# A change to a kernel

A Trainium2 kernel in Tile. Each change is traced through the code before it is run; then its result is given, and at the end why.

## The inputs

From the reference program:

~~~python
D_MODEL = 1024
BATCH = 1
SEQ = 2048
DEPTH = 1
CONV_CH = 512
CONV_WIDTH = 31
N_HEADS = 8
N_KV_HEADS = 2
HEAD_DIM = 64
WINDOW = 128
ATTN_BLOCK = 128
N_GROUPS = 4
EXPERTS_PER_GROUP = 8
N_EXPERTS = N_GROUPS * EXPERTS_PER_GROUP
EXPERT_TOP_K = 2
D_FF_EXPERT = 512
MOE_BLOCK = 128
NORM_EPS = 1e-6
Q_DIM = N_HEADS * HEAD_DIM
KV_DIM = N_KV_HEADS * HEAD_DIM
IN_COLS = 2 * CONV_CH + Q_DIM + 2 * KV_DIM + 2 * D_MODEL
kernel_name = "hybrid_conv_swa_sink_alibi_hiermoe"
_drawn_inputs = setup_inputs
def setup_inputs(seed: int = 0) -> dict:
    key = jax.random.key(seed)
    ks = jax.random.split(key, 24)
    f32 = jnp.float32
    def nrm(k, shape, scale):
        return jax.random.normal(k, shape, f32) * scale
    L = DEPTH
    return {
        "x": jax.random.normal(ks[0], (BATCH, SEQ, D_MODEL), f32),
        "g_mix": 1.0 + nrm(ks[1], (L, D_MODEL), 0.02),
        "w_in": nrm(ks[2], (L, D_MODEL, IN_COLS), D_MODEL ** -0.5),
        "w_dw": nrm(ks[3], (L, CONV_WIDTH, 1, CONV_CH), CONV_WIDTH ** -0.5),
        "b_dw": nrm(ks[4], (L, CONV_CH), 0.02),
        "ln_conv_g": 1.0 + nrm(ks[5], (L, CONV_CH), 0.02),
        "ln_conv_b": nrm(ks[6], (L, CONV_CH), 0.02),
        "sinks": nrm(ks[7], (L, N_HEADS), 0.5),
        "w_conv_out": nrm(ks[8], (L, CONV_CH, D_MODEL), CONV_CH ** -0.5),
        "w_attn_out": nrm(ks[9], (L, Q_DIM, D_MODEL), Q_DIM ** -0.5),
        "w_out": nrm(ks[10], (L, D_MODEL, D_MODEL), D_MODEL ** -0.5),
        "g_ffn": 1.0 + nrm(ks[11], (L, D_MODEL), 0.02),
        "w_group": nrm(ks[12], (L, D_MODEL, N_GROUPS), D_MODEL ** -0.5),
        "b_group": nrm(ks[13], (L, N_GROUPS), 0.01),
        "w_expert": nrm(ks[14], (L, D_MODEL, N_EXPERTS), D_MODEL ** -0.5),
        "b_expert": nrm(ks[15], (L, N_EXPERTS), 0.01),
        "w_gate": nrm(ks[16], (L, N_EXPERTS, D_MODEL, D_FF_EXPERT), D_MODEL ** -0.5),
        "w_up": nrm(ks[17], (L, N_EXPERTS, D_MODEL, D_FF_EXPERT), D_MODEL ** -0.5),
        "w_down": nrm(ks[18], (L, N_EXPERTS, D_FF_EXPERT, D_MODEL), D_FF_EXPERT ** -0.5),
        "g_final": 1.0 + nrm(ks[19], (D_MODEL,), 0.02),
    }
def setup_inputs(seed=0):
    import zlib
    import numpy as np
    out = dict(_drawn_inputs(seed))
    spreads = {}
    factors = {'g_mix': 3.146,
     'ln_conv_g': 10.199,
     'ln_conv_b': 11.262,
     'sinks': 37.742,
     'b_group': 24.378,
     'b_expert': 18.337,
     'g_final': 8.059,
     'b_dw': 6.489,
     'g_ffn': 4.526}
    for name, (base, spread) in spreads.items():
        noise = np.random.default_rng([zlib.crc32(name.encode()), seed]).standard_normal(out[name].shape)
        drawn = base * np.exp(spread * noise) if base else spread * noise
        out[name] = __import__('jax').numpy.asarray(drawn.astype(out[name].dtype))
    for name, factor in factors.items():
        out[name] = (out[name] * factor).astype(out[name].dtype)
    return out
~~~

## The kernel

This version passes the check below. Parts that the changes do not touch are left out, as marked.

~~~python
from contextlib import ExitStack
import concourse.bass as bass
import concourse.tile as tile
from concourse import mybir
from concourse._compat import with_exitstack
from concourse.masks import make_identity
F32 = mybir.dt.float32
F32R = mybir.dt.float32r
BF16 = mybir.dt.bfloat16
I32 = mybir.dt.int32
AF = mybir.ActivationFunctionType
OP = mybir.AluOpType
AX = mybir.AxisListType
ENG = mybir.EngineType
PSUM = bass.MemoryType.PSUM
T, D = 2048, 1024
CC, CW = 512, 31
NH, HD, WIN = 8, 64, 128
NG, EG, NE = 4, 8, 32
FF = 512
# ... lines 21 to 26 stand in the diff
NBMAX = T // 128
KD = D // 128
BIG = 1.0e30
def _f(ap):
    return ap.bitcast(F32)
def rsqrt(nc, pool, x, shape, scale, tag):
    V = nc.vector
    v = pool.tile(shape, F32, name=tag + "v")
    V.tensor_scalar(v, x, scale, EPS, op0=OP.mult, op1=OP.add)
    r = pool.tile(shape, F32, name=tag + "r")
    nc.scalar.activation(r, v, AF.Sqrt)
    V.reciprocal(r, r)
    V.tensor_tensor(v, v, r, OP.mult)
    V.tensor_tensor(v, v, r, OP.mult)
    V.tensor_scalar(v, v, -0.5, 1.5, op0=OP.mult, op1=OP.add)
    V.tensor_tensor(r, r, v, OP.mult)
    return r
class Dense:
    def __init__(self, tc, ctx, con, a, d):
        self.tc, self.nc, self.con, self.a, self.d = tc, tc.nc, con, a, d
        ec = ctx.enter_context
        self.xn = ec(tc.tile_pool(name="xn", bufs=1))
        self.gm = ec(tc.tile_pool(name="gm", bufs=24))
        self.raw = ec(tc.tile_pool(name="draw", bufs=3))
        self.whi = ec(tc.tile_pool(name="dwhi", bufs=3))
        self.wlo = ec(tc.tile_pool(name="dwlo", bufs=3))
        self.wk = ec(tc.tile_pool(name="dwk", bufs=1))
        self.sm = ec(tc.tile_pool(name="dsm", bufs=2))
        self.ps = ec(tc.tile_pool(name="dps", bufs=1, space=PSUM))
        wk = self.wk
        self.hist = wk.tile([128, 4, CW - 1], F32, name="hist")
        self.nc.vector.memset(self.hist, 0.0)
        self.khi, self.klo, self.vhi, self.vlo = [
            wk.tile([128, 128 + TC], F32R, name=n) for n in ("khi", "klo", "vhi", "vlo")]
        self.xhi, self.xlo = [self.xn.tile([128, KD, TC], F32R, name=n) for n in ("xhi", "xlo")]
        self.qhi, self.qlo = [wk.tile([128, 4, TC], F32R, name=n) for n in ("qhi", "qlo")]
    def unit(self, dt=F32):
        return self.gm.tile([128, CW - 1 + TC], dt, name="gm")
    def scratch(self):
        return self.wk.tile([128, TC], F32, name="sg", bufs=3)
    def mm(self):
        return self.ps.tile([128, 512], F32, name="mm", bufs=4)
    def tp(self):
        return self.ps.tile([128, 512], F32, name="tp", bufs=2)
# ... lines 71 to 87 stand in the diff
            (wh, wl), (xh, xl) = ws[k], xs[k]
            for i, (w, x) in enumerate(((wh, xh), (wh, xl), (wl, xh))):
# ... lines 90 to 136 stand in the diff
                next(self.bg[0])
# ... lines 138 to 172 stand in the diff
        self.acc.append(a)
        nc.vector.tensor_scalar(a, v[:, 0:TC], con.cw[:, t, 0:1], con.cw[:, t, CW:CW + 1], op0=OP.mult, op1=OP.add)
        yield
# ... lines 176 to 193 stand in the diff
        nc.scalar.activation(t2, rs, AF.Square)
# ... lines 195 to 317 stand in the diff
            nc.sync.dma_start(self.d.h[rows, :], hs[i])
            sq = self.scratch().bitcast(BF16)
            nc.scalar.activation(sq, hs[i], AF.Square, accum_out=ss[:, i:i + 1])
        rs = self.rstd(ss, NT, D)
        for i in range(NT):
# ... lines 323 to 350 stand in the diff
        def t(name, *s, dt=F32):
            return sm.tile([128, NT] + list(s), dt, name=name, bufs=1)
        def bc(ap, n):
            return ap.unsqueeze(2).to_broadcast([128, NT, n])
        def io(ap, n):
            return ap[:, 0:n].unsqueeze(1).to_broadcast([128, NT, n])
        def argmax(x, n, tag):
            mx = t(tag + "m")
            V.tensor_reduce(mx, x, AX.X, OP.max)
            eq = t(tag + "q", n)
            V.tensor_tensor(eq, x, bc(mx, n), OP.is_equal)
            V.tensor_tensor(eq, eq, io(con.iom, n), OP.mult)
            ix = t(tag + "i")
            V.tensor_reduce(ix, eq, AX.X, OP.min)
# ... lines 365 to 367 left out
        gl = L[:, :, 0:NG]
# ... lines 369 to 371 left out
        nc.scalar.activation(gs, gs, AF.Exp)
        pg = t("pg")
        V.tensor_reduce(pg, gs, AX.X, OP.add)
        V.reciprocal(pg, pg)
        em = t("em", NG, EG)
        el = L[:, :, NG:].rearrange("p i (g e) -> p i g e", e=EG)
        for i in range(NT):
            V.tensor_tensor(em[:, i], el[:, i], goh[:, i, :].unsqueeze(2).to_broadcast([128, NG, EG]), OP.mult)
        ei = t("ei", EG)
        V.tensor_reduce(ei, em.rearrange("p i g e -> p i e g"), AX.X, OP.add)
        m1, i1, o1 = argmax(ei, EG, "a")
        e2 = t("e2", EG)
        V.scalar_tensor_tensor(e2, o1, -BIG, ei, op0=OP.mult, op1=OP.add)
        m2, i2, _ = argmax(e2, EG, "b")
        ex = t("ex")
        V.tensor_tensor(ex, m2, m1, OP.subtract)
        nc.scalar.activation(ex, ex, AF.Exp)
        r = t("r")
        V.tensor_scalar(r, ex, 1.0, None, op0=OP.add)
        V.reciprocal(r, r)
        V.tensor_tensor(r, r, pg, OP.mult)
# ... lines 393 to 395 left out
        V.tensor_tensor(w[:, :, 1, 1], r, ex, OP.mult)
        nc.gpsimd.iota(ent[:, :, :, 0], pattern=[[128, NT], [0, 2]], base=c * TC, channel_multiplier=1)
        eid = t("eid", 2)
        gb = t("gb")
        V.tensor_scalar(gb, gix, float(EG), float(32 * EG + 32), op0=OP.mult, op1=OP.add)
        V.tensor_tensor(eid[:, :, 0], gb, i1, OP.add)
        V.tensor_tensor(eid[:, :, 1], gb, i2, OP.add)
        oh = t("oh", 2, NE)
        for k in range(2):
            V.tensor_tensor(oh[:, :, k, :], con.io32k.unsqueeze(1).to_broadcast([128, NT, NE]), bc(eid[:, :, k], NE),
                            OP.is_equal)
        A = t("A", NE, dt=BF16)
        V.tensor_tensor(A, oh[:, :, 0, :], oh[:, :, 1, :], OP.add)
        pp = self.tp()
        for i in range(NT):
# ... lines 411 to 414 left out
        o = pp[:, NT * NE:(NT + 1) * NE]
        for i in range(NT):
            nc.tensor.matmul(o, con.one, A[:, i, :], start=i == 0, stop=i == NT - 1)
        pos = t("pos", NE)
        V.tensor_tensor(pos, pp[:, 0:NT * NE].rearrange("p (i e) -> p i e", e=NE),
                        con.run.unsqueeze(1).to_broadcast([128, NT, NE]), OP.add)
        V.tensor_tensor(con.run, con.run, o, OP.add)
        for k in range(2):
            V.tensor_tensor(oh[:, :, k, :], oh[:, :, k, :], pos, OP.mult)
        sp = t("sp", 2)
        V.tensor_reduce(sp, oh, AX.X, OP.add)
# ... lines 426 to 429 left out
        V.tensor_copy(sh, si)
        rw = t("rw", 2)
        V.tensor_scalar(rw, eid, float(NBMAX), None, op0=OP.mult)
        V.scalar_tensor_tensor(rw, sp, float(NE * NBMAX), rw, op0=OP.mult, op1=OP.add)
        V.scalar_tensor_tensor(rw, sh, float(1 - 128 * NE * NBMAX), rw, op0=OP.mult, op1=OP.add)
        ri = t("ri", 2, dt=I32)
        V.tensor_copy(ri, rw)
        for i in range(NT):
            for k in range(2):
                st = nc.gpsimd.indirect_dma_start(
                    out=self.d.slots, out_offset=bass.IndirectOffsetOnAxis(ap=ri[:, i, k:k + 1], axis=0),
                    in_=ent[:, i, k, :], in_offset=None)
                for o in self.d.scat:
# ... lines 443 to 470 stand in the diff
        self.order = dict((i, i) for i in range(FIXED))
        ec = ctx.enter_context
        self.raw = ec(tc.tile_pool(name="raw", bufs=RAW, reuse_waits="tile"))
        self.w = ec(tc.tile_pool(name="w", bufs=WBUF, reuse_waits="tile"))
        wk = self.wk = ec(tc.tile_pool(name="mwk", bufs=1, reuse_waits="tile"))
        self.ps = ec(tc.tile_pool(name="mps", bufs=1, space=PSUM))
        self.W, self.sl, self.code = {}, {}, {}
    def setup(self):
        wk = self.wk
        self.h = wk.tile([128, FF], F32, name="h")
        self.pidx = wk.tile([128, 1], I32, name="pidx")
        self.xb = wk.tile([128, D], F32, name="xb")
        self.xe = wk.tile([128, D], F32, name="xe")
        for t in (self.xb, self.xe):
            self.nc.gpsimd.memset(t, 0.0)
    def split(self, hi, lo, src):
        self.nc.scalar.copy(hi, src)
        self.nc.vector.tensor_sub(lo, src, _f(hi))
# ... lines 489 to 491 left out
    def fetch(self, i, cs):
        out = []
        for c in cs if i < NE else ():
            r = self.raw.tile([128, 1024], F32, name="r")
            if c < KD:
                src = self.of((self.a.w_gate, self.a.w_up)[c % 2], i).rearrange("(k p) c -> p k c", p=128)
                self.nc.sync.dma_start(r.rearrange("p (k c) -> p k c", c=FF), src[:, c // 2 * 2:c // 2 * 2 + 2, :])
            else:
                src = self.of(self.a.w_down, i)
                self.nc.sync.dma_start(r, src[(c - KD) * 128:(c - KD + 1) * 128, :])
            w = self.w.tile([128, 2, 1024], F32R, name="w")
            self.W.setdefault(i, {})[c] = (w[:, 0, :], w[:, 1, :])
            out.append((w, r))
        return out
    def halve(self, ws):
        for w, r in ws:
            self.split(w[:, 0, :], w[:, 1, :], r)
    def load(self, i, cs):
        self.halve(self.fetch(i, cs))
    def load_slots(self, i):
        if i >= NE:
            return
        t = self.wk.tile([128, NBMAX, 2], I32, name="sl", bufs=4)
# ... lines 515 to 528 left out
    def px(self, base):
        return self.ps.tile([128, 512], F32, name="pxb" if base else "pxe", bufs=2)
    def pend_h(self, base):
        nc = self.nc
        ph = self.px(base)
        for f in range(4):
            nc.tensor.transpose(ph[:, f * 128:(f + 1) * 128], self.h[:, f * 128:(f + 1) * 128], self.con.ident)
        hi = self.wk.tile([128, 512], F32R, name="hThi")
        lo = self.wk.tile([128, 512], F32R, name="hTlo")
        self.split(hi, lo, ph)
        return hi, lo
    def down(self, W, hT):
        nc = self.nc
        py = [self.ps.tile([128, 512], F32, name=f"py{s}", bufs=1) for s in range(2)]
        for f in range(4):
            fs = slice(f * 128, (f + 1) * 128)
            whi, wlo = W[KD + f]
            for i, (h, w) in enumerate(((hT[0], whi), (hT[0], wlo), (hT[1], whi))):
# ... lines 547 to 557 left out
    def block(self, e, col, xg, pend, rest=(), mid=None, after=None, base=False):
        nc, con = self.nc, self.con
        tag = "b" if base else "e"
        xhi = self.wk.tile([128, D], F32R, name="xh" + tag)
        xlo = self.wk.tile([128, D], F32R, name="xl" + tag)
        def tx(s):
            pt = self.px(base)
# ... lines 565 to 567 left out
            ss = slice(s * 512, (s + 1) * 512)
            self.split(xhi[:, ss], xlo[:, ss], pt)
        pg = self.ps.tile([128, FF], F32, name="pg", bufs=1)
        pu = self.ps.tile([128, FF], F32, name="pu", bufs=1)
        def gate_up(k0, k1):
            W = self.W[e]
            for x, part in ((xhi, 0), (xhi, 1), (xlo, 0)):
                for k in range(k0, k1):
                    st, sp = k == 0 and x is xhi and part == 0, k == KD - 1 and x is xlo
# ... lines 577 to 590 left out
        py = self.down(pend, hT) if pend is not None else None
# ... lines 592 to 600 left out
    def run(self):
        tc, nc = self.tc, self.nc
        self.load_slots(0)
        self.load_slots(1)
        self.gather(self.col(0, 0)[0], self.xb)
        for e in range(NE):
            v = self.code[e]
            more = v > NE + NE - 1
            for case in tc.Switch({ENG.Pool: more}, 2):
                if case == 1:
                    self.gather(self.col(e, 1)[0], self.xe)
            nxt = []
            def early():
                self.load_slots(e + 2)
                if e + 1 < NE:
                    self.gather(self.col(e + 1, 0)[0], self.xb)
            def after():
                nxt.extend(self.fetch(e + 1, range(AHEAD)))
                for case in tc.Switch({ENG.Activation: more, ENG.DVE: more}, 2):
                    if case == 0:
                        self.halve(nxt)
            self.block(e, self.col(e, 0), self.xb, self.W.get(e - 1), range(AHEAD, 12),
                       early, after, True)
            self.W.pop(e - 1, None)
            self.extra(e, 1, v, nxt)
        self.scatter(self.down(self.W[NE - 1], self.pend_h(True)))
    def extra(self, e, b, v, nxt):
        tc = self.tc
        with tc.If(v > b * NE + NE - 1):
            if b < 4:
                def mid():
# ... lines 632 to 641 left out
def expert_order(tc, pool, con, pt):
# ... lines 643 to 646 left out
    V.scalar_tensor_tensor(kr, con.run, big, con.io32k, op0=OP.mult, op1=OP.add)
# ... lines 648 to 655 left out
    last = float(NE - FIXED - 1)
# ... lines 657 to 666 left out
    V.tensor_scalar(nbf, con.run, 127.0, None, op0=OP.add)
# ... lines 668 to 678 left out
class NS:
    pass
def constants(tc, ctx, a):
    nc = tc.nc
    con = NS()
    p = ctx.enter_context(tc.tile_pool(name="con", bufs=1))
    con.pool = p
    con.ident = p.tile([128, 128], F32, name="ident")
    make_identity(nc, con.ident)
    con.eps = p.tile([128, 1], F32, name="eps")
    nc.vector.memset(con.eps, EPS)
    con.io32k = p.tile([128, NE], F32, name="io32k")
    nc.gpsimd.iota(con.io32k, pattern=[[1, NE]], base=0, channel_multiplier=0, allow_small_or_imprecise_dtypes=True)
    con.late = p.tile([128, NE], F32, name="late")
    nc.vector.memset(con.late, 1.0)
    nc.vector.memset(con.late[:, 0:FIXED], -1.0)
    con.pid = p.tile([128, 2], F32, name="pid")
    nc.gpsimd.iota(con.pid[:, 0:1], pattern=[[0, 1]], base=0, channel_multiplier=1, allow_small_or_imprecise_dtypes=True)
    nc.vector.tensor_scalar(con.pid[:, 1:2], con.pid[:, 0:1], float(FIXED), None, op0=OP.is_ge)
    con.run = p.tile([128, NE], F32, name="run")
    nc.vector.memset(con.run, 0.0)
    return con
def dense_constants(tc, ctx, con, a, dn):
    nc = tc.nc
    p = ctx.enter_context(tc.tile_pool(name="dcon", bufs=1))
    con.mean = p.tile([128, 128], F32, name="mean")
    nc.vector.memset(con.mean, 1.0 / CC)
    con.one = p.tile([128, 128], BF16, name="one")
    nc.vector.memset(con.one, 1.0)
    con.tri = p.tile([128, 128], BF16, name="tri")
    nc.gpsimd.affine_select(con.tri, con.one, [[1, 128]], OP.is_gt, 0.0, base=0, channel_multiplier=-1)
    con.bias = p.tile([128, NH, 2 * WIN], BF16, name="bias")
    con.iom = p.tile([128, EG], F32, name="iom")
    nc.gpsimd.iota(con.iom, pattern=[[1, EG]], base=-32, channel_multiplier=0, allow_small_or_imprecise_dtypes=True)
    con.sel = p.tile([128, 36], F32, name="sel")
    nc.vector.tensor_copy(con.sel, con.ident[:, 0:36])
    nc.vector.tensor_add(con.sel, con.sel, con.ident[:, 36:72])
    con.gffn = p.tile([128, D], F32, name="gffn")
    nc.scalar.dma_start(con.gffn, a.g_ffn.to_broadcast([128, D]))
    con.sinks = p.tile([128, NH], F32, name="sinks")
    nc.scalar.dma_start(con.sinks, a.sinks.to_broadcast([128, NH]))
    con.br = p.tile([128, 36], F32, name="br")
    nc.scalar.dma_start(con.br[:, 0:NG], a.b_group.to_broadcast([128, NG]))
    nc.scalar.dma_start(con.br[:, NG:], a.b_expert.to_broadcast([128, NE]))
    con.cw = p.tile([128, 4, CW + 3], F32, name="cw")
    con.gmix = p.tile([128, D], F32, name="gmix")
    nc.scalar.dma_start(con.gmix, a.g_mix.to_broadcast([128, D]))
    con.wr = p.tile([128, KD, 128], F32R, name="wr")
    rel = dn.scratch()[:, 0:2 * WIN]
# ... lines 728 to 730 left out
    for h in range(NH):
        nc.vector.tensor_scalar(con.bias[:, h, :], rel, -2.0 ** (-8.0 * (h + 1) / NH), None, op0=OP.mult)
    rows = dn.scratch()[0:CW + 3, :]
    nc.scalar.dma_start(rows[0:CW, :], a.w_dw)
    nc.scalar.dma_start(rows[CW:CW + 1, :], a.b_dw)
    nc.scalar.dma_start(rows[CW + 1:CW + 2, :], a.ln_conv_g)
    nc.scalar.dma_start(rows[CW + 2:CW + 3, :], a.ln_conv_b)
    for t in range(4):
        pc = dn.tp()[:, 0:CW + 3]
        nc.tensor.transpose(pc, rows[:, t * 128:(t + 1) * 128], con.ident[0:CW + 3, 0:CW + 3])
        nc.vector.tensor_copy(con.cw[:, t, :], pc)
    wr = dn.scratch()[:, 0:KD * 36].rearrange("p (k c) -> p k c", c=36)
    nc.scalar.dma_start(wr[:, :, 0:NG], a.w_group.rearrange("(k p) c -> p k c", p=128))
    nc.scalar.dma_start(wr[:, :, NG:], a.w_expert.rearrange("(k p) c -> p k c", p=128))
    z = dn.scratch()[:, 0:KD * 56].rearrange("p (k c) -> p k c", c=56)
    nc.vector.memset(z, 0.0)
    nc.vector.tensor_copy(con.wr[:, :, 72:128], z)
    nc.vector.tensor_copy(con.wr[:, :, 0:36], wr)
    nc.vector.tensor_sub(con.wr[:, :, 36:72], wr, _f(con.wr[:, :, 0:36]))
@with_exitstack
def block_kernel(ctx, tc, x, g_mix, w_in, w_dw, b_dw, ln_conv_g, ln_conv_b, sinks, w_conv_out, w_attn_out, w_out,
                 g_ffn, w_group, b_group, w_expert, b_expert, w_gate, w_up, w_down, g_final, out, dbg=None):
    nc = tc.nc
    a = NS()
    a.x, a.g_mix, a.w_in, a.w_dw = x[0], g_mix, w_in[0], w_dw.rearrange("o w i c -> (o w i) c")
    a.b_dw, a.ln_conv_g, a.ln_conv_b, a.sinks = b_dw, ln_conv_g, ln_conv_b, sinks
    a.w_conv_out, a.w_attn_out, a.w_out = w_conv_out[0], w_attn_out[0], w_out[0]
    a.g_ffn, a.w_group, a.b_group, a.w_expert, a.b_expert = g_ffn, w_group[0], b_group, w_expert[0], b_expert
    a.w_gate, a.w_up, a.w_down = w_gate[0], w_up[0], w_down[0]
    d = NS()
    d.h = nc.dram_tensor("h_scratch", [T + 128, D], F32, kind="Internal").ap()
    d.xn2 = nc.dram_tensor("xn2_scratch", [T, D], F32, kind="Internal").ap()
    d.slots = nc.dram_tensor("slot_scratch", [128 * NE * NBMAX, 2], I32, kind="Internal").ap()
    d.scat = []
    con = constants(tc, ctx, a)
    sv = d.slots.rearrange("(p c) w -> p c w", p=128)
    with tc.tile_pool(name="init", bufs=1) as ip:
        e = ip.tile([128, NE * NBMAX, 2], I32, name="empty")
        nc.vector.memset(e, 0)
        nc.gpsimd.iota(e[:, :, 0], pattern=[[0, NE * NBMAX]], base=T, channel_multiplier=1)
        nc.scalar.dma_start(sv, e)
        z = ip.tile([128, D], F32, name="zero")
        nc.vector.memset(z, 0.0)
        nc.scalar.dma_start(d.h[T:T + 128, :], z)
# ... lines 775 to 781 stand in the diff
        m.load(0, range(AHEAD))
        m.setup()
        m.row = expert_order(tc, mo, con, m.ps.tile([128, 512], F32, name="pxe", bufs=2))
        with tc.manual_schedule(engines={ENG.PE, ENG.Activation, ENG.DVE, ENG.Pool}):
            m.run()
    fp = ctx.enter_context(tc.tile_pool(name="fin", bufs=4))
    fc = ctx.enter_context(tc.tile_pool(name="finc", bufs=1))
    gf = fc.tile([128, D], F32, name="gf")
    nc.scalar.dma_start(gf, g_final.unsqueeze(0).to_broadcast([128, D]))
    for i in range(T // 128):
        rows = slice(i * 128, (i + 1) * 128)
        t = fp.tile([128, D], F32, name="ft")
        nc.sync.dma_start(t, d.h[rows, :])
        sq = fp.tile([128, D], F32, name="fsq", bufs=2)
        ss = fp.tile([128, 1], F32, name="fss")
        nc.scalar.activation(sq, t, AF.Square, accum_out=ss)
        rs = rsqrt(nc, fp, ss, [128, 1], 1.0 / D, "f")
        nc.vector.scalar_tensor_tensor(t, t, rs, gf, op0=OP.mult, op1=OP.mult)
        nc.sync.dma_start(out[0, rows, :], t)
_INS = ['x', 'g_mix', 'w_in', 'w_dw', 'b_dw', 'ln_conv_g', 'ln_conv_b', 'sinks', 'w_conv_out', 'w_attn_out', 'w_out',
        'g_ffn', 'w_group', 'b_group', 'w_expert', 'b_expert', 'w_gate', 'w_up', 'w_down', 'g_final']
_OUTS = [((1, 2048, 1024), 'float32')]
def kernel(**inputs):
# ... lines 805 to 807 left out
    from concourse import mybir as _mybir
    from concourse.bass_utils import run_bass_kernel_spmd as _run
    nc = _bacc.Bacc("TRN2", target_bir_lowering=False, num_devices=1)
    arrays, args = {}, []
    for name in _INS:
        arr = _np.ascontiguousarray(inputs[name])
        arrays[f"in_{name}_dram"] = arr
        args.append(nc.dram_tensor(f"in_{name}_dram", arr.shape, _mybir.dt.from_np(arr.dtype), kind="ExternalInput").ap())
    for i, (shape, dtype) in enumerate(_OUTS):
        dt = _mybir.dt.from_np(_np.dtype(dtype))
        args.append(nc.dram_tensor(f"out_{i}_dram", shape, dt, kind="ExternalOutput").ap())
# ... lines 819 to 822 left out
~~~

## The check

Each version is built for the chip and then run in the instruction-level simulator with its race detector on. The run must end, and the outputs must be finite and agree with the reference within bounds. A version can fail by a data race, a semaphore race, a deadlock, NaN or inf, wrong values, a read of memory that it has not written, or a refusal by the build. The simulator fills memory that was never written with NaN and refuses most reads of bytes that still belong to an earlier tile. Tile gives a tile its slot at its first write; tiles of one tag take their slots in the order in which the code first writes them, while other ready work may be reordered; a deadlock over slots is found when the kernel is built. The race detector takes semaphore waits and drains, with what follows from them, as order. Queue order serves between TensorE's matmuls and transposes, except in the row-tile case below; on another engine it does not order a compute instruction's write after an earlier compute instruction's read, whatever the distance. It also counts as data races, when nothing orders them, two engines on one PSUM bank and 32-partition quadrant, reads included; two matmuls from different row tiles of one tiling mode into one bank and quadrant; and two Pool instructions in which different Q7 cores both read or both write the same 16 partitions, the cores being counted from each operand's start partition. A wait on an engine's compute instruction covers its earlier compute instructions. Most reads of SBUF or PSUM bytes last written under another tensor's name are refused, padding included.

## Change 1, to the kernel above

~~~diff
--- before.py
+++ after.py
@@ -21,6 +21,8 @@
 EPS = 1e-6
 TC = 512
 NCH = T // TC
+FILL_A, FILL_B, FILL_C, FILL_F = 3, 3, 3, 5
+NORM_AT = 5
 NT = TC // 128
 RAW, WBUF, AHEAD = 8, 17, 4
 FIXED = 2
@@ -71,17 +73,57 @@
     def split(self, hi, lo, src):
         self.nc.scalar.copy(hi, src)
         self.nc.vector.tensor_sub(lo, src, _f(hi))
-    def weights(self, parts):
-        raw = self.raw.tile([128, 1024], F32, name="raw")
-        for dst, src in parts:
-            self.nc.sync.dma_start(dst(raw), src)
-        hi = self.whi.tile([128, 1024], F32R, name="whi")
-        lo = self.wlo.tile([128, 1024], F32R, name="wlo")
-        self.split(hi, lo, raw)
-        return hi, lo
-    def wcols(self, w, c0):
-        src = w.rearrange("(k p) c -> p k c", p=128)[:, :, c0:c0 + 128]
-        return self.weights([(lambda r: r.rearrange("p (k c) -> p k c", c=128), src)])
+    def plan(self):
+        win = self.a.w_in.rearrange("(k p) c -> p k c", p=128)
+        def cols(w, c0, n, p0=0, p1=128, s0=0, k0=0):
+            return (lambda r: r.rearrange("p (k c) -> p k c", c=256 if k0 else 128)[p0:p1, :, s0:s0 + n],
+                    w[:, :, c0:c0 + n])
+        def wide(w, cs, p0=0, p1=128):
+            return (lambda r: r.rearrange("p (k c) -> p k c", c=256)[p0:p1], w[:, :, cs])
+        conv = [[[cols(win, c0 + t * 128, 128)] for c0 in (CC, 0)] for t in range(4)]
+        q0 = 2 * CC
+        mid = [[cols(win, q0 + 512, 128)], [cols(win, q0 + 640, 128)]]
+        for j in range(4):
+            mid.append([cols(win, q0 + (j + 4 * s) * HD, HD, s0=s * HD) for s in range(2)])
+        for j in range(KD):
+            for s in range(2):
+                mid.append([cols(win, q0 + 768 + s * D + j * 128, 128)])
+        wao = self.a.w_attn_out.rearrange("(s j p) c -> s p j c", s=2, p=HD)
+        wco = self.a.w_conv_out.rearrange("(k p) c -> p k c", p=128)
+        for j in range(0, KD, 2):
+            cs = slice(j * 128, (j + 2) * 128)
+            mid.append([wide(wao[s], cs, 64 * s, 64 * s + 64) for s in range(2)])
+        for j in range(0, KD, 2):
+            mid.append([wide(wco, slice(j * 128, (j + 2) * 128))])
+        wo = self.a.w_out.rearrange("(k p) c -> p k c", p=128)
+        out = [[[wide(wo[:, 4 * s:4 * s + 4, :], slice(q * 256, (q + 1) * 256))] for s in range(2)] for q in range(4)]
+        for t in range(4):
+            yield from conv[t]
+        for c in range(NCH):
+            yield from mid
+            for q in range(4):
+                if c + 1 < NCH:
+                    yield from conv[q]
+                yield from out[q]
+    def fetch(self):
+        parts = next(self.wplan, None)
+        if parts:
+            raw = self.raw.tile([128, 1024], F32, name="raw")
+            for dst, src in parts:
+                self.nc.sync.dma_start(dst(raw), src)
+            self.wraw.append(raw)
+    def halve(self):
+        if self.wraw:
+            raw = self.wraw.pop(0)
+            hi = self.whi.tile([128, 1024], F32R, name="whi")
+            lo = self.wlo.tile([128, 1024], F32R, name="wlo")
+            self.split(hi, lo, raw)
+            self.wready.append((hi, lo))
+    def weights(self):
+        w = self.wready.pop(0)
+        self.fetch()
+        self.halve()
+        return w
     def prod3(self, out, ws, xs):
         n = len(ws)
         for k in range(n):
@@ -90,47 +132,45 @@
                 self.nc.tensor.matmul(out, w, x, start=k == 0 and i == 0, stop=k == n - 1 and i == 2)
     def rstd(self, ss, n, cnt):
         return rsqrt(self.nc, self.sm, ss, [128, n], 1.0 / cnt, "rs")
-    def norm_in(self, c):
+    def norm_x(self, c, i):
         nc, con = self.nc, self.con
-        for i in range(NT):
-            x = self.wk.tile([128, D], F32, name="x", bufs=2)
-            nc.sync.dma_start(x, self.a.x[c * TC + i * 128:c * TC + (i + 1) * 128, :])
-            sq = self.scratch().bitcast(BF16)
-            ss = self.sm.tile([128, 1], F32, name="ss")
-            nc.scalar.activation(sq, x, AF.Square, accum_out=ss)
-            rs = self.rstd(ss, 1, D)
-            nc.vector.scalar_tensor_tensor(x, x, rs, con.gmix, op0=OP.mult, op1=OP.mult)
-            for s in range(2):
-                p = self.tp()
-                for k in range(4):
-                    nc.tensor.transpose(p[:, k * 128:(k + 1) * 128], x[:, (4 * s + k) * 128:(4 * s + k + 1) * 128],
-                                        con.ident)
-                dst = (slice(None), slice(4 * s, 4 * s + 4), slice(i * 128, (i + 1) * 128))
-                self.split(self.xhi[dst], self.xlo[dst], p.rearrange("p (k t) -> p k t", t=128))
-        self.xT = [(self.xhi[:, k, :], self.xlo[:, k, :]) for k in range(KD)]
-    def proj(self, c0=None, w=None):
-        if w is None:
-            w = self.wcols(self.a.w_in, c0)
-        hi, lo = w
+        x = self.wk.tile([128, D], F32, name="x", bufs=2)
+        nc.sync.dma_start(x, self.a.x[c * TC + i * 128:c * TC + (i + 1) * 128, :])
+        sq = self.scratch().bitcast(BF16)
+        ss = self.sm.tile([128, 1], F32, name="ss")
+        nc.scalar.activation(sq, x, AF.Square, accum_out=ss)
+        rs = self.rstd(ss, 1, D)
+        nc.vector.scalar_tensor_tensor(x, x, rs, con.gmix, op0=OP.mult, op1=OP.mult)
+        return x
+    def norm_t(self, i, x):
+        for s in range(2):
+            p = self.tp()
+            for k in range(4):
+                self.nc.tensor.transpose(p[:, k * 128:(k + 1) * 128], x[:, (4 * s + k) * 128:(4 * s + k + 1) * 128],
+                                         self.con.ident)
+            dst = (slice(None), slice(4 * s, 4 * s + 4), slice(i * 128, (i + 1) * 128))
+            self.split(self.xhi[dst], self.xlo[dst], p.rearrange("p (k t) -> p k t", t=128))
+    def proj(self):
+        hi, lo = self.weights()
         p = self.mm()
-        self.prod3(p, [(hi[:, k * 128:(k + 1) * 128], lo[:, k * 128:(k + 1) * 128]) for k in range(KD)], self.xT)
+        self.prod3(p, [(hi[:, k * 128:(k + 1) * 128], lo[:, k * 128:(k + 1) * 128]) for k in range(KD)],
+                   [(self.xhi[:, k, :], self.xlo[:, k, :]) for k in range(KD)])
         return p
-    def conv_in(self, c, t):
+    def conv_in(self, t, fill):
         nc = self.nc
-        pg = self.proj(CC + t * 128)
+        pg = self.proj()
         sg = self.scratch()
         nc.scalar.activation(sg, pg, AF.Sigmoid)
-        self.behind(self.CONV_STEP)
-        pa = self.proj(t * 128)
+        self.behind(fill)
+        pa = self.proj()
         v = self.unit()
         nc.gpsimd.tensor_copy(v[:, 0:CW - 1], self.hist[:, t, :])
+        self.behind(fill)
         nc.vector.tensor_mul(v[:, CW - 1:], pa, sg)
         nc.gpsimd.tensor_copy(self.hist[:, t, :], v[:, TC:])
-        self.behind(self.CONV_STEP)
         if t == 0:
             self.acc = []
         self.bg.append(self.conv(t, v))
-    CONV_STEP = 5
     def behind(self, n):
         while n and self.bg:
             try:
@@ -138,35 +178,38 @@
                 n -= 1
             except StopIteration:
                 self.bg.pop(0)
+    def put(self, *steps):
+        self.side.extend(steps)
+    def step(self, n=1):
+        for _ in range(n):
+            if self.side:
+                self.side.pop(0)()
     def qkv(self, c):
         nc, con = self.nc, self.con
-        win = self.a.w_in.rearrange("(k p) c -> p k c", p=128)
-        q0 = 2 * CC
         if c:
             for t in (self.khi, self.klo, self.vhi, self.vlo):
                 nc.scalar.copy(t[:, 0:128], _f(t[:, TC:]))
-        p = self.proj(q0 + 512)
+        p = self.proj()
+        self.step()
+        self.behind(FILL_B)
         self.split(self.khi[:, 128:], self.klo[:, 128:], p)
-        self.behind(self.CONV_STEP)
-        p = self.proj(q0 + 640)
+        p = self.proj()
+        self.step()
+        self.behind(FILL_B)
         vc = self.scratch()
         nc.scalar.copy(vc, p)
-        pv = self.tp()
-        for i in range(NT):
-            nc.tensor.transpose(pv[:, i * 128:(i + 1) * 128], vc[:, i * 128:(i + 1) * 128], con.ident)
-        self.split(self.vhi[:, 128:], self.vlo[:, 128:], pv)
-        self.behind(self.CONV_STEP)
         for j in range(4):
-            parts = []
-            for s in range(2):
-                cs = q0 + (j + 4 * s) * HD
-                parts.append((lambda r, s=s: r.rearrange("p (k c) -> p k c", c=128)[:, :, s * HD:(s + 1) * HD],
-                              win[:, :, cs:cs + HD]))
-            p = self.proj(w=self.weights(parts))
+            p = self.proj()
+            if j == 0:
+                pv = self.tp()
+                for i in range(NT):
+                    nc.tensor.transpose(pv[:, i * 128:(i + 1) * 128], vc[:, i * 128:(i + 1) * 128], con.ident)
+                self.split(self.vhi[:, 128:], self.vlo[:, 128:], pv)
+            self.step()
+            self.behind(FILL_B)
             nc.scalar.activation(self.qhi[:, j, :], p, AF.Copy, scale=HD ** -0.5)
             nc.vector.scalar_tensor_tensor(self.qlo[:, j, :], p, HD ** -0.5, _f(self.qhi[:, j, :]),
                                            op0=OP.mult, op1=OP.subtract)
-            self.behind(self.CONV_STEP)
     def conv(self, t, v):
         nc, con = self.nc, self.con
         a = self.unit()[:, :TC]
@@ -176,18 +219,19 @@
         for j in range(1, CW):
             nc.vector.scalar_tensor_tensor(a, v[:, j:j + TC], con.cw[:, t, j:j + 1], a, op0=OP.mult, op1=OP.add)
             yield
-    def conv_norm(self, c):
+    def conv_norm(self):
         nc, con = self.nc, self.con
         pm = self.mm()
         for t in range(4):
             nc.tensor.matmul(pm, con.mean, self.acc[t], start=t == 0, stop=t == 3)
+        yield
+        pv = self.mm()
         for t in range(4):
             nc.vector.tensor_sub(self.acc[t], self.acc[t], pm)
-        pv = self.mm()
-        for t in range(4):
             sq = self.scratch()
             nc.scalar.activation(sq, self.acc[t], AF.Square)
             nc.tensor.matmul(pv, con.mean, sq, start=t == 0, stop=t == 3)
+        yield
         rs, t2 = self.scratch(), self.scratch()
         nc.scalar.activation(rs, pv, AF.Sqrt, bias=con.eps)
         nc.vector.reciprocal(rs, rs)
@@ -195,123 +239,179 @@
         nc.vector.scalar_tensor_tensor(t2, pv, EPS, t2, op0=OP.add, op1=OP.mult)
         nc.vector.tensor_scalar(t2, t2, -0.5, 1.5, op0=OP.mult, op1=OP.add)
         nc.vector.tensor_mul(rs, rs, t2)
+        yield
         self.y = []
         for t in range(4):
-            a = self.acc[t]
-            nc.vector.tensor_mul(a, a, rs)
-            nc.scalar.activation(a, a, AF.Silu, bias=con.cw[:, t, CW + 2:CW + 3], scale=con.cw[:, t, CW + 1:CW + 2])
+            nc.vector.tensor_mul(self.acc[t], self.acc[t], rs)
+        for t in range(4):
+            nc.scalar.activation(self.acc[t], self.acc[t], AF.Silu, bias=con.cw[:, t, CW + 2:CW + 3],
+                                 scale=con.cw[:, t, CW + 1:CW + 2])
+        yield
+        for t in range(4):
             hi, lo = self.unit(F32R)[:, :TC], self.unit(F32R)[:, :TC]
-            self.split(hi, lo, a)
+            self.split(hi, lo, self.acc[t])
             self.y.append((hi, lo))
-    def gate(self, j):
-        g = []
-        for s in range(2):
-            p = self.proj(2 * CC + 768 + s * D + j * 128)
-            t = self.unit()[:, :TC]
-            self.nc.scalar.activation(t, p, AF.Sigmoid)
-            g.append(t)
-            self.behind(self.CONV_STEP)
-        self.gates.append(g)
-    def attend(self, c, n, kv):
-        nc, con, wk, sm = self.nc, self.con, self.wk, self.sm
-        first = c == 0 and n == 0
-        k0 = 128 if first else 0
-        ps_ = slice(64 * kv, 64 * kv + 64)
-        qs = slice(n * 128, n * 128 + 128)
-        ks = slice(n * 128 + k0, n * 128 + 256)
-        S = wk.tile([128, 4, 256], F32, name="h", bufs=NT)
-        sink = con.sinks[:, kv * 4:kv * 4 + 4]
-        m = sm.tile([128, 4], F32, name="m")
+            if t == 1:
+                yield
+    def gate(self):
+        p = self.proj()
+        t = self.unit()[:, :TC]
+        self.gates.append(t)
+        return t, p
+    def at(self, c, i):
+        s = NS()
+        s.n, s.kv = i // 2, i % 2
+        s.k0 = 128 if c == 0 and s.n == 0 else 0
+        s.ps = slice(64 * s.kv, 64 * s.kv + 64)
+        s.qs = slice(s.n * 128, s.n * 128 + 128)
+        return s
+    def scores(self, s):
+        s.S = self.wk.tile([128, 4, 256], F32, name="h", bufs=NT)
+        ks = slice(s.n * 128 + s.k0, s.n * 128 + 256)
+        s.sc = []
         for pair in range(2):
             p = self.ps.tile([128, 2, 256], F32, name="sc", bufs=2)
+            s.sc.append(p)
             for hh in range(2):
                 j = pair * 2 + hh
                 ops = ((self.qhi, self.khi), (self.qhi, self.klo), (self.qlo, self.khi))
                 for i, (q, k) in enumerate(ops):
-                    nc.tensor.matmul(p[:, hh, k0:], q[ps_, j, qs], k[ps_, ks], start=i == 0, stop=i == 2)
-            for hh in range(2):
-                j = pair * 2 + hh
-                nc.vector.tensor_tensor_reduce(S[:, j, k0:], p[:, hh, k0:], con.bias[:, kv * 4 + j, k0:], 1.0,
-                                               sink[:, j:j + 1], OP.add, OP.max, m[:, j:j + 1])
+                    self.nc.tensor.matmul(p[:, hh, s.k0:], q[s.ps, j, s.qs], k[s.ps, ks], start=i == 0, stop=i == 2)
+    def softmax(self, s):
+        nc, con, sm = self.nc, self.con, self.sm
+        S, k0, kv = s.S, s.k0, s.kv
+        sink = con.sinks[:, kv * 4:kv * 4 + 4]
+        m = sm.tile([128, 4], F32, name="m")
+        for j in range(4):
+            nc.vector.tensor_tensor_reduce(S[:, j, k0:], s.sc[j // 2][:, j % 2, k0:], con.bias[:, kv * 4 + j, k0:],
+                                           1.0, sink[:, j:j + 1], OP.add, OP.max, m[:, j:j + 1])
         nm = sm.tile([128, 4], F32, name="nm")
         nc.vector.tensor_scalar(nm, m, -1.0, None, op0=OP.mult)
+        es = sm.tile([128, 4], F32, name="es")
+        nc.vector.tensor_tensor(es, sink, nm, OP.add)
         den = sm.tile([128, 4], F32, name="den")
+        nc.scalar.activation(es, es, AF.Exp)
         for j in range(4):
             nc.scalar.activation(S[:, j, k0:], S[:, j, k0:], AF.Exp, bias=nm[:, j:j + 1], accum_out=den[:, j:j + 1])
-        es = sm.tile([128, 4], F32, name="es")
-        nc.vector.tensor_tensor(es, sink, nm, OP.add)
-        nc.scalar.activation(es, es, AF.Exp)
-        nc.vector.tensor_tensor(den, den, es, OP.add)
-        rd = sm.tile([128, 4], F32, name="rd")
-        nc.vector.reciprocal(rd, den)
+        s.den, s.es = den, es
+    def scaled(self, s):
+        nc = self.nc
+        nc.vector.tensor_tensor(s.den, s.den, s.es, OP.add)
+        rd = self.sm.tile([128, 4], F32, name="rd")
+        nc.vector.reciprocal(rd, s.den)
         for j in range(4):
-            nc.vector.tensor_scalar(S[:, j, k0:], S[:, j, k0:], rd[:, j:j + 1], None, op0=OP.mult)
-        PT = {}
-        for kb in range(1 if first else 0, 2):
+            nc.vector.tensor_scalar(s.S[:, j, s.k0:], s.S[:, j, s.k0:], rd[:, j:j + 1], None, op0=OP.mult)
+    def probs_t(self, s):
+        s.kbs = range(1 if s.k0 else 0, 2)
+        s.P = []
+        for kb in s.kbs:
             p = self.tp()
             for j in range(4):
-                nc.tensor.transpose(p[:, j * 128:(j + 1) * 128], S[:, j, kb * 128:(kb + 1) * 128], con.ident)
-            hi = wk.tile([128, 512], F32R, name="phi", bufs=2)
-            lo = wk.tile([128, 512], F32R, name="plo", bufs=2)
+                self.nc.tensor.transpose(p[:, j * 128:(j + 1) * 128], s.S[:, j, kb * 128:(kb + 1) * 128],
+                                         self.con.ident)
+            hi = self.wk.tile([128, 512], F32R, name="phi", bufs=2)
+            lo = self.wk.tile([128, 512], F32R, name="plo", bufs=2)
             self.split(hi, lo, p)
-            PT[kb] = (hi, lo)
-        o = self.mm()
-        kbs = sorted(PT)
-        self.prod3(o, [(self.vhi[:, (n + kb) * 128:(n + kb + 1) * 128], self.vlo[:, (n + kb) * 128:(n + kb + 1) * 128])
-                       for kb in kbs], [PT[kb] for kb in kbs])
-        src = o[ps_, :].rearrange("p (j q) -> p j q", q=128)
-        self.split(self.qhi[ps_, :, qs], self.qlo[ps_, :, qs], src)
+            s.P.append((hi, lo))
+    def values(self, s):
+        s.o = self.mm()
+        self.prod3(s.o, [tuple(v[:, (s.n + kb) * 128:(s.n + kb + 1) * 128] for v in (self.vhi, self.vlo))
+                         for kb in s.kbs], s.P)
+    def heads(self, s):
+        src = s.o[s.ps, :].rearrange("p (j q) -> p j q", q=128)
+        self.split(self.qhi[s.ps, :, s.qs], self.qlo[s.ps, :, s.qs], src)
+    def mix(self, c):
+        nc = self.nc
+        self.gates = []
+        cur, last = self.at(c, 0), None
+        self.scores(cur)
+        self.softmax(cur)
+        self.scaled(cur)
+        norm = self.conv_norm()
+        for i in range(8):
+            nxt = self.at(c, i + 1) if i < 7 else None
+            if nxt:
+                self.scores(nxt)
+            ta, pa = self.gate()
+            if last:
+                self.heads(last)
+            if nxt:
+                self.softmax(nxt)
+            nc.scalar.activation(ta, pa, AF.Sigmoid)
+            self.step()
+            if i >= NORM_AT:
+                next(norm, None)
+            self.behind(FILL_C)
+            if nxt:
+                self.scaled(nxt)
+            self.probs_t(cur)
+            tb, pb = self.gate()
+            nc.scalar.activation(tb, pb, AF.Sigmoid)
+            self.step()
+            self.behind(FILL_C)
+            if i == NORM_AT - 1:
+                self.behind(1000)
+            if i >= NORM_AT:
+                next(norm, None)
+            self.values(cur)
+            cur, last = nxt, cur
+        for _ in norm:
+            pass
+        self.heads(last)
     def merge_attn(self, c):
         nc = self.nc
-        wao = self.a.w_attn_out.rearrange("(s j p) c -> s p j c", s=2, p=HD)
         for j in range(0, KD, 2):
-            cs = slice(j * 128, (j + 2) * 128)
-            r3 = lambda r: r.rearrange("p (k c) -> p k c", c=256)
-            hi, lo = self.weights([(lambda r: r3(r)[0:64], wao[0, :, :, cs]), (lambda r: r3(r)[64:128], wao[1, :, :, cs])])
+            hi, lo = self.weights()
+            if c + 1 < NCH:
+                x = self.norm_x(c + 1, j // 2)
             for s in range(2):
                 p = self.mm()
                 self.prod3(p, self.wtiles(hi, lo, s), [(self.qhi[:, k, :], self.qlo[:, k, :]) for k in range(4)])
-                ga = self.gates[j + s][1]
+                ga = self.gates[2 * (j + s) + 1]
                 nc.vector.tensor_mul(ga, ga, p)
+            if c + 1 < NCH:
+                self.norm_t(j // 2, x)
     @staticmethod
     def wtiles(hi, lo, s):
         return [(hi[:, k * 256 + s * 128:k * 256 + (s + 1) * 128], lo[:, k * 256 + s * 128:k * 256 + (s + 1) * 128])
                 for k in range(4)]
     def merge_conv(self, c):
         nc = self.nc
-        wco = self.a.w_conv_out.rearrange("(k p) c -> p k c", p=128)
         self.mg = []
         for j in range(0, KD, 2):
-            cs = slice(j * 128, (j + 2) * 128)
-            hi, lo = self.weights([(lambda r: r.rearrange("p (k c) -> p k c", c=256), wco[:, :, cs])])
+            hi, lo = self.weights()
             for s in range(2):
                 p = self.mm()
                 self.prod3(p, self.wtiles(hi, lo, s), self.y)
-                gc, ga = self.gates[j + s]
+                gc, ga = self.gates[2 * (j + s):2 * (j + s) + 2]
                 nc.vector.tensor_mul(p, gc, p)
                 nc.vector.tensor_add(p, ga, p)
                 mh, ml = self.unit(F32R)[:, :TC], self.unit(F32R)[:, :TC]
                 self.split(mh, ml, p)
                 self.mg.append((mh, ml))
-    def out_proj(self, c):
-        nc, con, wk = self.nc, self.con, self.wk
-        hs = []
+    def out_proj(self, c, q):
+        nc = self.nc
+        if q == 0:
+            self.hs = []
+            for i in range(NT):
+                h = self.wk.tile([128, D], F32, name="h", bufs=NT)
+                nc.sync.dma_start(h, self.a.x[c * TC + i * 128:c * TC + (i + 1) * 128, :])
+                self.hs.append(h)
+        cs = slice(q * 256, (q + 1) * 256)
+        ws = []
+        for s in range(2):
+            hi, lo = self.weights()
+            ws += [(hi[:, k * 256:(k + 1) * 256], lo[:, k * 256:(k + 1) * 256]) for k in range(4)]
         for i in range(NT):
-            h = wk.tile([128, D], F32, name="h", bufs=NT)
-            nc.sync.dma_start(h, self.a.x[c * TC + i * 128:c * TC + (i + 1) * 128, :])
-            hs.append(h)
-        wo = self.a.w_out.rearrange("(k p) c -> p k c", p=128)
-        for q in range(4):
-            cs = slice(q * 256, (q + 1) * 256)
-            ws = []
-            for s in range(2):
-                hi, lo = self.weights([(lambda r: r.rearrange("p (k c) -> p k c", c=256), wo[:, 4 * s:4 * s + 4, cs])])
-                ws += [(hi[:, k * 256:(k + 1) * 256], lo[:, k * 256:(k + 1) * 256]) for k in range(4)]
-            for i in range(NT):
-                p = self.mm()
-                ts = slice(i * 128, (i + 1) * 128)
-                self.prod3(p[:, :256], [(mh[:, ts], ml[:, ts]) for mh, ml in self.mg], ws)
-                nc.vector.tensor_add(hs[i][:, cs], hs[i][:, cs], p[:, :256])
+            p = self.mm()
+            ts = slice(i * 128, (i + 1) * 128)
+            self.prod3(p[:, :256], [(mh[:, ts], ml[:, ts]) for mh, ml in self.mg], ws)
+            if i % 2:
+                self.behind(FILL_F)
+            nc.vector.tensor_add(self.hs[i][:, cs], self.hs[i][:, cs], p[:, :256])
+    def norm_h(self, c):
+        nc, con = self.nc, self.con
+        hs = self.hs
         ss = self.sm.tile([128, NT], F32, name="ss")
         for i in range(NT):
             rows = slice(c * TC + i * 128, c * TC + (i + 1) * 128)
@@ -323,28 +423,41 @@
             rows = slice(c * TC + i * 128, c * TC + (i + 1) * 128)
             nc.vector.scalar_tensor_tensor(hs[i], hs[i], rs[:, i:i + 1], con.gffn, op0=OP.mult, op1=OP.mult)
             nc.sync.dma_start(self.d.xn2[rows, :], hs[i])
-        self.hs = hs
     def router(self, c):
         nc, con, wk, sm = self.nc, self.con, self.wk, self.sm
-        pl = self.mm()
-        for k in range(KD):
+        st = NS()
+        hs = self.hs
+        def turn(k):
             p = self.tp()
             for i in range(NT):
-                nc.tensor.transpose(p[:, i * 128:(i + 1) * 128], self.hs[i][:, k * 128:(k + 1) * 128], con.ident)
+                nc.tensor.transpose(p[:, i * 128:(i + 1) * 128], hs[i][:, k * 128:(k + 1) * 128], con.ident)
             hi = wk.tile([128, 512], F32R, name="phi", bufs=2)
             lo = wk.tile([128, 512], F32R, name="plo", bufs=2)
             self.split(hi, lo, p)
-            nc.tensor.matmul(pl, con.wr[:, k, :], hi, start=k == 0, stop=False)
-            nc.tensor.matmul(pl, con.wr[:, k, :], lo, start=False, stop=k == KD - 1)
-        lt = self.scratch()
-        nc.scalar.copy(lt, pl)
-        pt = self.tp()
-        for i in range(NT):
-            nc.tensor.matmul(pt[:, i * 36:(i + 1) * 36], lt[:, i * 128:(i + 1) * 128], con.sel, start=True, stop=True)
-        L = sm.tile([128, NT, 36], F32, name="L", bufs=1)
-        ptv = pt[:, 0:NT * 36].rearrange("p (i e) -> p i e", e=36)
-        nc.vector.tensor_tensor(L, ptv, con.br.unsqueeze(1).to_broadcast([128, NT, 36]), OP.add)
-        self.route(c, L)
+            return hi, lo
+        def logits(k, x):
+            if k == 0:
+                st.pl = self.mm()
+            nc.tensor.matmul(st.pl, con.wr[:, k, :], x[0], start=k == 0, stop=False)
+            nc.tensor.matmul(st.pl, con.wr[:, k, :], x[1], start=False, stop=k == KD - 1)
+        def pair(k):
+            if k:
+                logits(k - 2, st.x[0])
+                logits(k - 1, st.x[1])
+            if k < KD:
+                st.x = turn(k), turn(k + 1)
+        def last():
+            lt = self.scratch()
+            nc.scalar.copy(lt, st.pl)
+            pt = self.tp()
+            for i in range(NT):
+                nc.tensor.matmul(pt[:, i * 36:(i + 1) * 36], lt[:, i * 128:(i + 1) * 128], con.sel, start=True,
+                                 stop=True)
+            L = sm.tile([128, NT, 36], F32, name="L", bufs=1)
+            ptv = pt[:, 0:NT * 36].rearrange("p (i e) -> p i e", e=36)
+            nc.vector.tensor_tensor(L, ptv, con.br.unsqueeze(1).to_broadcast([128, NT, 36]), OP.add)
+            self.route(c, L)
+        return [lambda: self.norm_h(c)] + [lambda k=k: pair(k) for k in range(0, KD + 1, 2)] + [last]
     def route(self, c, L):
         nc, con, sm = self.nc, self.con, self.sm
         V = nc.vector
@@ -443,28 +556,31 @@
                     self.tc.declare_no_dep(st.ins, o.ins, reason="rows of another assignment")
                 self.d.scat.append(st)
     def run(self):
-        self.bg = []
-        self.norm_in(0)
+        self.bg, self.side = [], []
+        self.wplan, self.wraw, self.wready = self.plan(), [], []
+        x = [self.norm_x(0, 0)]
+        for _ in range(3):
+            self.fetch()
+        for i in range(NT):
+            if i + 1 < NT:
+                x.append(self.norm_x(0, i + 1))
+            self.norm_t(i, x[i])
+            if i >= 2:
+                self.halve()
+        self.fetch()
+        for t in range(4):
+            self.conv_in(t, FILL_A)
         for c in range(NCH):
-            self.gates = []
-            for t in range(0 if c == 0 else 2, 4):
-                self.conv_in(c, t)
             self.qkv(c)
-            for i in range(8):
-                self.gate(i)
-                if i == 6:
-                    self.behind(1000)
-                    self.conv_norm(c)
-                self.attend(c, i // 2, i % 2)
+            self.mix(c)
             self.merge_attn(c)
             self.merge_conv(c)
-            if c + 1 < NCH:
-                self.norm_in(c + 1)
-            self.out_proj(c)
-            if c + 1 < NCH:
-                for t in range(2):
-                    self.conv_in(c + 1, t)
-            self.router(c)
+            for q in range(4):
+                if c + 1 < NCH:
+                    self.conv_in(q, FILL_F)
+                self.out_proj(c, q)
+            self.side = self.router(c)
+        self.step(1000)
 class Moe:
     def __init__(self, tc, ctx, con, a, d):
         self.tc, self.nc, self.con, self.a, self.d = tc, tc.nc, con, a, d
@@ -775,7 +891,8 @@
     with ExitStack() as dctx:
         dn = Dense(tc, dctx, con, a, d)
         dense_constants(tc, dctx, con, a, dn)
-        dn.run()
+        with tc.manual_schedule(engines={ENG.PE, ENG.Activation, ENG.DVE, ENG.Pool}):
+            dn.run()
     with ExitStack() as mctx:
         mo = mctx.enter_context(tc.tile_pool(name="ord", bufs=1))
         m = Moe(tc, mctx, con, a, d)
~~~

### Trace

1. Hunks in order.
- Constants: FILL_A/B/C = 3, FILL_F = 5, NORM_AT = 5.
- `weights` becomes `plan`/`fetch`/`halve`/`weights`: tags "raw", "whi", "wlo", 3 slots each, and a Python queue of prefetched weights.
- `norm_in` splits into `norm_x` and `norm_t`: tags "x", "tp", and `xhi`/`xlo`. `proj` loses its column and weight arguments, `conv_in` its chunk argument.
- `put`/`step` add a side list; `qkv` calls `step` six times, and the V transpose moves after the first Q projection.
- `conv_norm` becomes a generator with five yields: "mm", "sg" and "gm" tiles.
- `gate` makes one "gm" tile per call. `attend` splits into `at`, `scores`, `softmax`, `scaled`, `probs_t`, `values`, `heads`; `mix` drives them.
- The merges index a flat `gates`; `out_proj` goes by quarter; `norm_h` and `router` become steps.
- `run` is reordered, and `dn.run()` now sits inside `manual_schedule` for PE, Activation, DVE and Pool.

2. Does the plan order match the consumers? The first eight entries are (CC, 0) for t = 0..3, and `conv_in` projects the gate and then the value. `mid` gives K, V, four Q, 16 gates, four attention and four convolution merges. Then each q has two conv entries (if c+1 < 4) and two output ones, as `run` calls `conv_in(q)` before `out_proj(c, q)`. The order agrees. After the last entry, `next(self.wplan, None)` gives None and `wraw` drains.

3. Do the weight slots cycle? Three raws are fetched, halves happen at i = 2 and 3, then a fourth is fetched: `wready` = 2, `wraw` = 2. One `weights()` pops A, fetches into a raw slot already halved, and halves C: A, B, C occupy the three whi slots. In `proj`, A's matmuls come before the next halve. In `out_proj` two calls come in a row: the second halves D into A's slot while A's matmuls are emitted later. Those matmuls need A and B (split), `mg` (split) and four "mm" slots, whose earlier readers all precede D's split on Activation and DVE. PE runs all four blocks, A is released, and D proceeds. No cycle here.

4. Does the router's held PSUM tile matter? `st.pl` is taken at the third step (qkv j = 0) and read by `last`, the seventh step, in mix i = 0. Other "mm" tiles pass between, each read soon after; with slots from a free pool three remain. PSUM tags: mm 4, tp 2, sc 2, eight banks. It fits.

5. Tag "h": `hs` holds all four slots. The turns end with `pair(6)`, step five of six in `qkv`, so they are emitted before `scores` writes the first S in `mix`. `pair(8)` reads "phi"/"plo" tiles and `con.wr`, no tile of tag "h". That order is sound.

6. Tag "gm": `self.gm = ec(tc.tile_pool(name="gm", bufs=24))` is unchanged, and `unit` always uses the name "gm", so F32 and F32R tiles share 24 slots. Do the live tiles ever exceed 24? Chunk 0, after four `conv_in`: four v and up to four a, so 8 at most. In `mix`, i = 0..4 add ten gate tiles: 18. At i == 4, `self.behind(1000)` drains all convolutions, so the v tiles are finished: acc 4 + gates 10 = 14.

7. Now the `norm` generator by hand. Two `next` calls per trip from i = 5:
- i = 5: first call does the mean matmuls, second the squares and `pv`. No gm tile.
- i = 6: third call does rs, fourth the multiply and Silu in place in acc.
- i = 7: `ta` has been taken, so gates = 15 and acc = 4, total 19. The fifth call does t = 0: hi, lo give 21, acc[0] ends, 20. t = 1: 22, acc[1] ends, 21. The yield at `if t == 1` stops here.
- `tb, pb = self.gate()` takes gate tile 16: total 22 (16 gates, 4 y, acc[2], acc[3]).
- The sixth call: t = 2 takes hi, lo: 24, exactly full. acc[2] ends: 23.
- t = 3: hi takes slot 24. lo needs a 25th.

8. Can anything free a slot for that lo? `self.split(hi, lo, self.acc[t])` is a scalar copy into hi and then `tensor_sub(lo, src, _f(hi))`. The subtraction reads acc[3] and hi and is itself the first write of lo, so acc[3] cannot be released before it, nor can hi. The six earlier y tiles are read in `merge_conv` through `self.prod3(p, self.wtiles(hi, lo, s), self.y)`, later. Could a gate go early? Gates 2j+1 are rewritten in `merge_attn` and read in `merge_conv`; the even ones are read only by `nc.vector.tensor_mul(p, gc, p)`. Both come after the split, and that multiply needs `p`, which is a product with all of y, lo[3] included. The wait therefore closes on itself: lo[3] waits for a gate, acc or y slot, and each of those waits for lo[3].

9. Was the count different before? The removed loop ran `conv_norm` at i == 6, after `gate(6)`: 14 gates. At its t = 3: 14 + 6 + acc[3] + 2 = 23; the last two gates then made 16 + 8 = 24. So 24 was enough for the old order, and the added demand comes from both tiles of trip 7 being taken before the generator's last part. Under `manual_schedule` PE writes no tile here; Activation writes the gate tile `tb` with its sigmoid before the t = 2 and t = 3 copies in its program order, so that the last gate tile cannot be put off. Tiles of one tag also take their first writes in code order.

10. Remaining places. In the overlap of `out_proj` and `conv_in`, mg 16 + v 4 + a 4 = 24 at most, just inside. `hist` is copied to v before the later copy rewrites it, both on Pool, under Tile's waits. `norm_t(c + 1)` rewrites `xhi`/`xlo` after all gate projections of chunk c. `self.step(1000)` runs the last router's steps, and the `k=k` default binds properly. `es` Exp and `den` accumulation write separate tiles. No space growth is seen.

11. Weighing: the order of weights, the whi/wlo rotation, the "h" tag and the PSUM tags close. The "gm" tag needs 25 live tiles in chunk 0 at i = 7, t = 3, on every schedule, since Activation's order is fixed. It is met while the build assigns slots, before any value is computed. The forecast is a deadlock over slots, reported at build.

Verdict before the run: it deadlocks (chance of passing: 5 in 100).

### Result

The version deadlocked.

~~~text
DeadlockException: Deadlock detected!
Tile x_2136 (needed by I-2137, InstDMACopy from kernel.py::138) is waiting for a slot of tag 'x' (without tag= or offset=, a tile's tag is its name) of pool 'dwk' (bufs=2); all of that tag's slots are held by x_2010, x_2073.
Tile gm_1992 (needed by I-1994, InstTensorTensor from kernel.py::75) is waiting for a slot of tag 'gm' (without tag= or offset=, a tile's tag is its name) of pool 'gm' (bufs=24); all of that tag's slots are held by gm_1045, gm_1114, gm_1169, gm_1247, gm_1305, gm_1383, gm_1441, gm_1520, gm_1552, gm_1637, gm_1717, gm_1790, gm_1874, gm_1923, gm_1927, gm_1928, gm_1931, gm_1932, gm_1985, gm_1987, gm_1988, gm_1991, gm_923, gm_990.
Tile raw_2067 (needed by I-2068, InstDMACopy from kernel.py::113) is waiting for a slot of tag 'raw' (without tag= or offset=, a tile's tag is its name) of pool 'draw' (bufs=3); all of that tag's slots are held by raw_1891, raw_1953, raw_2004.
If the tiles on a line above must be live at the same time, raise bufs= for their tag or give some of them another tag.
  line 936, in kernel: with _tile.TileContext(nc) as tc:
~~~

## Trying a fix

Steps 7 to 9 found it: gm_1992 is lo[3], wanted by I-1994, `tensor_sub` in `split`, while 16 gates, seven y tiles and acc[3] hold all 24 slots. The waits for x_2136 and raw_2067 follow from the stalled DVE queue. `NORM_AT = 5` splits too late.

~~~diff
--- before.py
+++ after.py
@@ -23,5 +23,5 @@
 NCH = T // TC
 FILL_A, FILL_B, FILL_C, FILL_F = 3, 3, 3, 5
-NORM_AT = 5
+NORM_AT = 4
 NT = TC // 128
 RAW, WBUF, AHEAD = 8, 17, 4
~~~

With `NORM_AT = 4` the sixth generator call ends trip 6. At t = 3 there are 14 gates, eight y tiles and acc[3], 23 in all; once acc[3] ends, trip 7 adds two gates for exactly 24. `behind(1000)` moves to trip 3, still before the mean matmuls. No space is added, and the mm and sg lifetimes keep their spacing. The risk is a second fault in the manually ordered pipeline that the build never reached. Chance of passing: 84 in 100.

The patched version passed the check.

The run confirms that the `gm` shortage was the fault: with only `NORM_AT` changed, the waits on `x` and `raw` went too, and no second fault showed. The patched version was not run on a chip. The patch cures the fault and keeps the interleaved normalisation. It gives up some filling: the two `behind(FILL_C)` calls of trip 4 now find `bg` empty. Finishing the generator before the second gate of trip 7 would also fit, at 15 + 8 + 1 = 24.

## Why change 1 failed

A tag whose `bufs` slots are all held by live tiles cannot serve another. The message reports exactly such a wait, and by the check's text a deadlock over slots is found when the kernel is built. Before the change the lines were protected by their place: `conv_norm` ran whole after `gate(6)`, while 14 gates were live, so both y halves of t = 3 fitted beside `acc[3]` and the last two gates followed.

On a chip. The build stops while the instructions are being ordered, so no program exists and nothing reaches a chip.

The trace in hindsight. Steps 7 and 8 decided it, and their count holds. Step 9 has one false phrase, "PE writes no tile here": PE writes the PSUM tile `pb` through `proj`; what holds is that PE writes no tile of the `gm` tag. Its old count is right. Step 5 has another: `scores` only makes the tile `S` and writes PSUM; the first write of `S` is the `tensor_tensor_reduce` in `softmax`, which comes later still, so the step's conclusion stands. The pass of the patched version supports the places closed in steps 2 to 5 and 10, among them `mg` 16 + v 4 + a 4 = 24 and the two `hist` copies with Pool inside `manual_schedule`, since it differs from the failing version in `NORM_AT` alone.

To carry over. When a stage is cut into a generator and interleaved with a loop that also allocates from its tag, count the live tiles at each resume point, counting a split's source, `hi` and `lo` together, against `bufs`.
